# A change to a kernel

A Trainium2 kernel in Tile. Each change is traced through the code before it is run; then its result is given, and at the end why.

## The inputs

From the reference program:

~~~python
D_MODEL = 1024
BATCH = 1
SEQ = 1024
DEPTH = 2
RW_HEAD = 64
RW_WIDTH = D_MODEL // 2
RW_HEADS = RW_WIDTH // RW_HEAD
RW_DECAY_LORA = 64
RW_AAA_LORA = 64
RW_GATE_LORA = 128
RW_GN_EPS = 64e-5
RW_IN = 3 * RW_WIDTH + RW_DECAY_LORA + RW_AAA_LORA + RW_GATE_LORA
GLA_HEADS = 4
GLA_DK = 64
GLA_DV = 128
GLA_GATE_LORA = 16
GLA_GATE_TAU = 16.0
GLA_IN = 2 * GLA_HEADS * GLA_DK + 2 * GLA_HEADS * GLA_DV + GLA_GATE_LORA
S5_GROUP = 16
S5_WIDTH = D_MODEL // 2
S5_GROUPS = S5_WIDTH // S5_GROUP
S5_STATE = 64
HG_DK = 128
HG_WIDTH = D_MODEL // 2
HG_HEADS = HG_WIDTH // HG_DK
HG_DV = HG_WIDTH // HG_HEADS
CD_IN = S5_WIDTH + 4 * HG_WIDTH
CHUNK = 64
NORM_EPS = 1e-5
MOE_GROUPS = 4
MOE_PER_GROUP = 8
N_EXPERTS = MOE_GROUPS * MOE_PER_GROUP
EXPERT_HIDDEN = 512
TOP_K = 2
MOE_BLOCK = 128
DN_ALPHA = (2.0 * DEPTH) ** 0.25
DN_BETA = (8.0 * DEPTH) ** -0.25
N_EVEN = (DEPTH + 1) // 2
N_ODD = DEPTH // 2
kernel_name = "hybrid_rwkv7_gla_s5_hgrn2_hmoe_deepnorm"
~~~

The reference program's inputs, by name, type and shape:

~~~text
x: float32 [1, 1024, 1024]
ab_w_in: float32 [1, 1024, 3344]
rw_mu: float32 [1, 1792]
rw_w0: float32 [1, 512]
rw_w2: float32 [1, 64, 512]
rw_a0: float32 [1, 512]
rw_a2: float32 [1, 64, 512]
rw_g2: float32 [1, 128, 512]
rw_k_k: float32 [1, 512]
rw_k_a: float32 [1, 512]
rw_r_k: float32 [1, 8, 64]
rw_gn_g: float32 [1, 512]
rw_gn_b: float32 [1, 512]
gla_gk_w2: float32 [1, 16, 256]
gla_gk_b: float32 [1, 256]
gla_norm_g: float32 [1, 128]
ab_w_out: float32 [1, 1024, 1024]
cd_w_in: float32 [1, 1024, 2560]
s5_a_re: float32 [1, 32, 64]
s5_a_im: float32 [1, 32, 64]
s5_log_dt: float32 [1, 32]
s5_b_re: float32 [1, 32, 64, 16]
s5_b_im: float32 [1, 32, 64, 16]
s5_c_re: float32 [1, 32, 16, 64]
s5_c_im: float32 [1, 32, 16, 64]
s5_d: float32 [1, 512]
s5_glu_w: float32 [1, 512, 512]
s5_glu_b: float32 [1, 512]
hg_lb: float32 [2, 512]
hg_norm_g: float32 [1, 128]
cd_w_out: float32 [1, 1024, 1024]
ln1_g: float32 [2, 1024]
ln1_b: float32 [2, 1024]
moe_wg: float32 [2, 1024, 4]
moe_bg: float32 [2, 4]
moe_we: float32 [2, 4, 1024, 8]
moe_be: float32 [2, 4, 8]
moe_w1: float32 [2, 32, 1024, 512]
moe_w3: float32 [2, 32, 1024, 512]
moe_w2: float32 [2, 32, 512, 1024]
ln2_g: float32 [2, 1024]
ln2_b: float32 [2, 1024]
~~~

## The kernel

This version passes the check below. Parts that the changes do not touch are left out, as marked.

~~~python
import math
from contextlib import ExitStack
import concourse.bass as bass
import concourse.tile as tile
from concourse import mybir
from concourse.bass import ds
F32 = mybir.dt.float32
F32R = mybir.dt.float32r
F16 = mybir.dt.float16
I32 = mybir.dt.int32
U8 = mybir.dt.uint8
AF = mybir.ActivationFunctionType
OP = mybir.AluOpType
AX = mybir.AxisListType
PSUM = bass.MemoryType.PSUM
DRAM = bass.MemoryType.DRAM
T = 1024
D = 1024
NT = 8
KT = 8
ALPHA = 4.0 ** 0.25
EPS = 1e-5
# ... lines 23 to 29 stand in the diff
        self.ctx, self.tc, self.nc = ctx, tc, tc.nc
        self.a = args
# ... lines 32 to 37 stand in the diff
    def dump(self, name, ap):
        if name in self.dbg:
            self.nc.sync.dma_start(self.dbg[name], ap)
    def setup(self):
        nc, c = self.nc, self.const
        self.jp = self.iota(c, "jp", [[1, 128]], mult=-1)
        self.ident = c.tile([128, 128], F32, name="ident")
        nc.vector.tensor_scalar(self.ident, self.jp, 0.0, None, op0=OP.is_equal)
        self.onecol = c.tile([128, 1], F32, name="onecol")
        nc.vector.memset(self.onecol, 1.0)
        self.jf = self.iota(c, "jf", [[1, 128]])
        p = self.iota(c, "pcol", [[0, 1]], mult=1)
        self.pdiv, fl = {}, c.tile([128, 7], F32, name="pdiv")
        for i, s in enumerate((1, 2, 4, 8, 16, 32, 64)):
            self.pdiv[s] = fl[:, i:i + 1]
            nc.vector.tensor_scalar(fl[:, i:i + 1], p, 1.0 / s, -0.5 + 0.5 / s, op0=OP.mult, op1=OP.add)
        self.round_(fl)
        self.p64 = c.tile([128, 1], F32, name="p64")
        nc.vector.scalar_tensor_tensor(self.p64, self.pdiv[64], -64.0, p, op0=OP.mult, op1=OP.add)
    def iota(self, pool, name, pattern, base=0, mult=0):
        t = pool.tile([128] + [n for _, n in pattern], F32, name=name)
        self.nc.gpsimd.iota(t, pattern=pattern, base=base, channel_multiplier=mult, allow_small_or_imprecise_dtypes=True)
        return t
    def store(self, dst, src):
        self.nc.gpsimd.dma_start(dst, src)
    def round_(self, x):
        for m in (12582912.0, -12582912.0):
            self.nc.vector.tensor_scalar(x, x, m, None, op0=OP.add)
    def floordiv(self, pool, src, s, shape, name):
        m = pool.tile(shape, F32, name=name)
        self.nc.vector.tensor_scalar(m, src, 1.0 / s, -0.5 + 0.5 / s, op0=OP.mult, op1=OP.add)
        self.round_(m)
        return m
# ... lines 71 to 80 stand in the diff
        raw = self.const.tile([n, 128], F32, name=name + "_r")
        for r, c0, v in rows:
            if v.shape[0] >= 128:
                m = v.shape[0] // 128
                nc.sync.dma_start(raw[r:r + m, :], v.rearrange("(r c) -> r c", c=128))
            else:
                nc.sync.dma_start(raw[r:r + 1, c0:c0 + v.shape[0]], v.rearrange("(r c) -> r c", r=1))
        pt = self.bank("iv")
        nc.tensor.transpose(pt[:, :n], raw[:n, :], self.ident[:n, :n])
        col = self.const.tile([128, n], F32, name=name)
        nc.vector.tensor_copy(col, pt[:, :n])
        return col
    def load_hT(self, hi, lo, src_dram, n, at=0):
        nc = self.nc
        for i in range(4):
            if i < 2 or "Q" not in self.place:
                x = self.wpool.tile([128, D], F32, tag="wraw128", bufs=2, name="xrow")
            else:
                x = self.work("Q", (128, 8, 3, 64), bufs=2).rearrange("p a b c -> p (a b c)")[:, :D]
            t0 = 512 * n + 128 * i
            nc.sync.dma_start(x, src_dram[t0:t0 + 128, :])
            self.hT_tile(hi, lo, x, at + 128 * i)
    def wload(self, pool, w, segs, width=128, bufs=2):
        nc = self.nc
        raw = pool.tile([128, KT, width], F32, tag=f"wraw{width}", bufs=bufs, name="wraw")
        wr = w.rearrange("(k p) c -> p k c", p=128)
        for c0, n, at in segs:
            nc.sync.dma_start(raw[:, :, at:at + n], wr[:, :, c0:c0 + n])
        hi = pool.tile([128, KT, width], F32R, tag=f"whi{width}", bufs=bufs, name="whi")
        lo = pool.tile([128, KT, width], F32R, tag=f"wlo{width}", bufs=bufs, name="wlo")
        self.split(hi, lo, raw, nc.gpsimd)
        return hi, lo
    def pj(self):
        return self.bank("pj")
    def proj_T(self, w, hT, n=0):
        nc = self.nc
        wh, wl = w
        xh, xl = (x[:, :, 512 * n:512 * n + 512] for x in hT)
        dst = self.pj()
        for k in range(KT):
            nc.tensor.matmul(dst, wh[:, k, :], xh[:, k, :], start=(k == 0), stop=False)
            nc.tensor.matmul(dst, wh[:, k, :], xl[:, k, :], start=False, stop=False)
            nc.tensor.matmul(dst, wl[:, k, :], xh[:, k, :], start=False, stop=(k == KT - 1))
        return dst
    def mm1(self, lhsT, rhs, tag="pp"):
        p = self.bank(tag)
        self.nc.tensor.matmul(p, lhsT, rhs, start=True, stop=True)
        return p
    def sigmoid(self, dst, src, bias=None):
        nc = self.nc
        if bias is None:
            nc.vector.tensor_scalar(dst, src, -43.0, None, op0=OP.max)
        else:
            nc.vector.tensor_scalar(dst, src, bias, -43.0, op0=OP.add, op1=OP.max)
# ... lines 135 to 137 left out
    def rwkv_consts(self, pool):
        nc = self.nc
        def mask(name, col, x, op, n=64):
            m = pool.tile([128, n], F32, name=name)
            nc.vector.tensor_scalar(m, x if len(x.shape) == 2 else x.rearrange("p a b c -> p (a b c)"), col, None, op0=op)
            return m
        with self.tc.tile_pool(name="rwc", bufs=1, reuse_waits="tile") as tmp:
# ... lines 145 to 151 left out
            for s in (1, 2, 4, 8, 16, 32):
                it = self.iota(tmp, f"it{s}", [[2, 32 // s], [-1000 if s == 1 else 1000, 2], [0, s]],
                               base=1000 if s == 1 else 0)
                rows = tmp.tile([128, 1], F32, name=f"rows{s}")
                nc.vector.scalar_tensor_tensor(rows, self.pdiv[64], -64.0 / s, self.pdiv[s], op0=OP.mult, op1=OP.add)
                if s > 1:
                    nc.vector.tensor_scalar(rows, rows, -1.0, None, op0=OP.add)
                self.lev[s] = mask(f"lev{s}", rows, it, OP.is_equal)
# ... lines 160 to 162 left out
    def shift_mix(self, p, n, i, dst):
        nc = self.nc
        mu, omu, prev = self.rk["C"][:, i:i + 1], self.rk["omu"][:, i:i + 1], self.rk["prev"][:, i:i + 1]
        nc.scalar.activation(dst, p, AF.Copy, scale=omu)
# ... lines 167 to 171 left out
    def rwkv_setup(self):
        nc, a = self.nc, self.a
        mu = a["rw_mu"][0]
        rows = [(0, 0, mu[0:512]), (4, 0, mu[512:576]), (4, 64, mu[1600:1664]), (5, 0, mu[576:1088]),
# ... lines 176 to 178 left out
        C = self.params("rwp", rows)
        cst = self.cpool
        def col(name, src, m, b):
            t = cst.tile([128, src.shape[1]], F32, name=name)
            nc.vector.tensor_scalar(t, src, m, b, op0=OP.mult, op1=OP.add)
            return t
# ... lines 185 to 193 left out
        S = cst.tile([128, 4, 64], F32, name="rwS")
        nc.vector.memset(S, 0.0)
        self.rk = dict(C=C, omu=col("omu", C[:, 0:14], -1.0, 1.0), oka=col("oka", C[:, 26:30], -1.0, 1.0),
# ... lines 197 to 199 left out
    def rwkv(self, n, hT, ydram, early):
# ... lines 201 to 204 left out
        p = self.proj_T(early.pop(0), hT)
# ... lines 206 to 212 left out
        p = self.proj_T(early.pop(0), hT)
        self.shift_mix(p, n, 13, sgl)
        self.sigmoid(sgl, sgl)
        for pr in range(4):
            m = []
            for name, c0, mi in (("k", 576, 5), ("r", 0, 0), ("v", 1088, 9)):
                p = self.proj_T(self.wload(self.wpool, w_in, [(c0 + pr * 128, 128, 0)]), hT)
                t = self.work(name, bufs=3)
                self.shift_mix(p, n, mi + pr, t)
                m.append(t)
# ... lines 223 to 225 left out
    def work(self, name, shape=(128, 512), bufs=1):
        tag, bufs = self.tags.get(name, (name, bufs))
        return self.place.get(tag, self.mpool).tile(list(shape), F32, tag=tag, bufs=bufs, name=name)
    def rwkv_half(self, pr, n, k, r_, v, wlal, sgl, ydram):
        nc, K, work = self.nc, self.rk, self.work
        C, lora = K["C"], K["lora"]
        cs = slice(pr * 128, (pr + 1) * 128)
        ts = slice(512 * n, 512 * n + 512)
        H = (slice(0, 64), slice(64, 128))
        def col(i):
            return C[:, i + pr:i + pr + 1]
# ... lines 237 to 240 left out
        self.sigmoid(sg, p, bias=col(14))
        cum = work("cum")
        nc.vector.tensor_tensor_scan(cum, self.cmask.rearrange("p c t -> p (c t)"), sg, 0.0, op0=OP.mult, op1=OP.add)
        P = work("P")
# ... lines 245 to 251 left out
        self.sigmoid(av, p, bias=col(18))
        sq = work("tmp", bufs=2)
        nc.scalar.activation(sq, k, AF.Square, scale=col(22))
# ... lines 255 to 260 left out
        nc.vector.scalar_tensor_tensor(kk, k, col(22), inv, op0=OP.mult, op1=OP.mult)
        t1 = work("tmp", bufs=2)
        nc.vector.tensor_scalar(t1, av, col(26), K["oka"][:, pr:pr + 1], op0=OP.mult, op1=OP.add)
# ... lines 264 to 275 left out
        nc.vector.scalar_tensor_tensor(r_, r_, col(30), k, op0=OP.mult, op1=OP.mult)
# ... lines 277 to 287 left out
        def piv():
            return self.bank("iv").rearrange("p (a b) -> p a b", b=64)
# ... lines 290 to 292 left out
        for c in range(8):
            nc.tensor.matmul(pv[64:128, c, :], vd[0:64, c, :], self.ident[0:64, 0:64], start=True, stop=True)
            nc.tensor.matmul(pv[0:64, c, :], vd[64:128, c, :], self.ident[64:128, 64:128], start=True, stop=True)
        nc.scalar.activation(UV[64:128, :, 0, :], pv[64:128], AF.Copy)
        nc.scalar.activation(UV[0:64, :, 1, :], pv[0:64], AF.Copy)
        nc.gpsimd.tensor_copy(SV[64:128, 0:8, 0, :], UV[64:128, :, 0, :])
        nc.gpsimd.tensor_copy(SV[0:64, 0:8, 1, :], UV[0:64, :, 1, :])
        for h in range(2):
            pv = piv()
            for c in range(8):
                nc.tensor.transpose(pv[:, c, :], BK[H[h], c, :, :], self.ident[H[h], H[h]])
            nc.scalar.activation(BT[:, h], pv, AF.Copy)
        ml = self.m_lt[:, None, :].to_broadcast([128, 4, 64])
        me = self.m_le[:, None, :].to_broadcast([128, 4, 64])
        for h in range(2):
            r, rk = H[h], H[1 - h]
            for g in range(2):
# ... lines 310 to 313 left out
                s = slice(4 * g, 4 * g + 4)
# ... lines 315 to 336 left out
        py = self.bank("y", (128, 8, 64))
        for c in range(8):
            pg = self.bank("ch", (128, 64))
            for h in range(2):
                nc.tensor.matmul(pg[H[h]], Q[:, c, 2 * h, :], SV[:, c, h, :], start=True, stop=True)
            G = work("G", (128, 64), bufs=2)
            nc.scalar.activation(G, pg, AF.Copy)
            pu = self.bank("ch", (128, 64))
# ... lines 345 to 347 left out
            nc.scalar.activation(UV[64:128, c, 1, :], pu[64:128], AF.Copy)
            if c < 7 or n == 0:
                pS = self.bank("ch", (128, 64))
# ... lines 351 to 356 left out
            for h in range(2):
                r = H[h]
                nc.tensor.matmul(py[r, c, :], UV[:, c, h, :], R2[:, h, c, :], start=True, stop=False)
                nc.tensor.matmul(py[r, c, :], SV[r, c, h, :], Q[r, c, 1, :], start=False, stop=True)
        y = work("y")
        nc.scalar.activation(y, py.rearrange("p c t -> p (c t)"), AF.Copy)
        p = self.mm1(self.blk, y, "po")
# ... lines 364 to 366 left out
        p = self.mm1(self.blk, sq, "po")
# ... lines 368 to 371 left out
        nc.vector.tensor_scalar(y, y, col(34), col(38), op0=OP.mult, op1=OP.add)
        nc.vector.tensor_tensor(y, y, bon, op=OP.add)
        p = self.mm1(lora[:, 1, cs], sgl, "po")
        nc.vector.tensor_tensor(y, y, p, op=OP.mult)
        self.store(ydram[pr, :, ts], y)
    def gla_consts(self, pool):
        nc = self.nc
        self.glev = {}
        with self.tc.tile_pool(name="glc", bufs=1, reuse_waits="tile") as tmp:
# ... lines 381 to 389 left out
    def token_major(self, src, name, bufs=2):
        nc = self.nc
        p = self.bank("iv", (128, 4, 128))
        for c in range(4):
            nc.tensor.transpose(p[:, c, :], src[:, 128 * c:128 * c + 128], self.ident)
        t = self.work(name, (128, 4, 128), bufs=bufs)
        nc.scalar.activation(t, p, AF.Copy)
        return t
    def gla_core(self, n, q, k, f, heads, S, norm_g, store):
# ... lines 399 to 402 left out
        d, at = f, 0
        for s in (0, 1, 2, 4, 8, 16, 32, 64):
            L, R = (k if s < 2 else Ke), Q if s else q
            for i, (r, _, _, _) in enumerate(heads):
                p = self.bank("iv", (128, 4, 128))
# ... lines 408 to 444 left out
        for c in range(4):
            src = S if c == 0 else St[:, c - 1, :]
            nc.vector.scalar_tensor_tensor(St[:, c, :], src, d[:, c:c + 1], pS[:, c, :], op0=OP.mult, op1=OP.add)
        for i, (r, V, gate, row) in enumerate(heads):
            po = self.bank("y", (128, 4, 128))
            for c in range(4):
                cc = slice(128 * c, 128 * c + 128)
                nc.tensor.matmul(po[:, c, :], S[r, :] if c == 0 else St[r, c - 1, :], Q[r, cc], start=True, stop=False)
                nc.tensor.matmul(po[:, c, :], V[:, c, :], SC[i][:, c, :], start=False, stop=True)
            o = work("go", bufs=2)
            nc.scalar.activation(o, po.rearrange("p c t -> p (c t)"), AF.Copy)
            sq = work("ptmp")
            nc.scalar.activation(sq, o, AF.Square)
            p = self.mm1(self.ones, sq, "po")
# ... lines 459 to 469 left out
    def gla_setup(self):
# ... lines 471 to 473 left out
        w2 = cst.tile([32, 256], F32, name="gkw2")
        nc.sync.dma_start(w2[0:16, :], a["gla_gk_w2"][0])
        nc.sync.dma_start(w2[16:32, :], a["gla_gk_w2"][0])
        raw = cst.tile([128, KT, 16], F32, name="gkraw")
        nc.sync.dma_start(raw, a["ab_w_in"][0].rearrange("(k p) c -> p k c", p=128)[:, :, 2816:2832])
        w = cst.tile([128, KT, 80], F32R, name="gkw")
        nc.vector.memset(w.bitcast(F32), 0.0)
        self.split(w[:, :, 0:16], w[:, :, 16:32], raw)
        S = cst.tile([128, 2, 128], F32, name="glS")
        nc.vector.memset(S, 0.0)
        self.gl = dict(C=C, w2=w2, w=w, S=S)
    def gla(self, n, hT, ydram, last):
        nc, G, work = self.nc, self.gl, self.work
        w_in = self.a["ab_w_in"][0]
        p = self.pj()
        for k in range(KT):
            for x in hT:
                nc.tensor.matmul(p[:80], G["w"][:, k, :], x[:, k, :], start=(k == 0 and x is hT[0]),
                                 stop=(k == KT - 1 and x is hT[1]))
        low = work("glow", (32, 512), bufs=2)
        nc.scalar.activation(low, p[:32], AF.Copy)
        def proj(c0):
            return self.proj_T(self.wload(self.wpool, w_in, [(c0, 128, 0)]), hT)
# ... lines 497 to 499 left out
        for blk in range(2):
            bc = G["C"][:, blk:blk + 1]
            p = self.mm1(G["w2"][:, 128 * blk:128 * blk + 128], low)
# ... lines 503 to 507 left out
            nc.vector.tensor_tensor(f, f, t, op=OP.subtract)
            nc.scalar.activation(f, f, AF.Exp, scale=1.0 / 16)
            q, k = work("gq"), work(f"gk{blk}")
            nc.scalar.activation(q, proj(1792 + 128 * blk), AF.Copy, scale=0.125)
            nc.scalar.activation(k, proj(2048 + 128 * blk), AF.Copy)
            heads = []
            for h in range(2):
                hh = 2 * blk + h
                vT = work(f"gvT{blk}", bufs=2)
                nc.scalar.activation(vT, proj(2304 + 128 * hh), AF.Copy)
                V = self.token_major(vT, "gV", bufs=4)
                gate = self.silu_gate(proj(2832 + 128 * hh), "ggate", 3)
                heads.append((slice(64 * h, 64 * h + 64), V, gate, 4 + hh))
# ... lines 521 to 523 left out
    RINGS = dict(pj="ab", iv="cd", pp="e", po="f", y="g", ch="h")
    def bank(self, use, shape=(128, 512)):
        ring = self.rings[use]
        self.turn[use] = (self.turn.get(use, -1) + 1) % len(ring)
        return self.ps.tile(list(shape), F32, tag=ring[self.turn[use]], name="b" + use)
    def bcast_row(self, pool, v, name):
        n = v.shape[0]
# ... lines 531 to 533 left out
    def layer_norm(self, pool, r, g, b, out, engine=None):
# ... lines 535 to 546 left out
        (engine or nc.gpsimd).tensor_tensor(out, r, b, op=OP.add)
    def rows(self, ap, i):
        return ap[128 * i:128 * i + 128, :]
    def out_weights(self, l, w_out):
        es = ExitStack()
        pool = es.enter_context(self.tc.tile_pool(name=f"ow{l}", bufs=1, side="right", reuse_waits="tile"))
        raws = [pool.tile([128, D], F32, name=f"oraw{i}") for i in range(4)]
        W = [tuple(pool.tile([128, D], F32R, name=f"wo{x}{k}") for x in "hl") for k in range(KT)]
        for k in range(KT):
            self.nc.sync.dma_start(raws[k % 4], w_out[128 * k:128 * k + 128, :])
            self.split(W[k][0], W[k][1], raws[k % 4], self.nc.gpsimd)
        return es, W
    def out_ln1(self, l, src, ydram, W, hdram, ypool, pool):
        nc, a = self.nc, self.a
        L = self.rpool.tile([128, NT, 36], F32, name="logits")
        def project(i):
            ts = slice(128 * i, 128 * i + 128)
            r = pool.tile([128, D], F32, tag="or", bufs=3, name="or")
            nc.sync.dma_start(r, self.rows(src, i))
            yr = ypool.tile([128, KT, 128], F32, tag="oyr", bufs=2, name="oyr")
            nc.sync.dma_start(yr, ydram.rearrange("k p t -> p k t")[:, :, ts])
            yh = ypool.tile([128, KT, 128], F32R, tag="oyh", bufs=2, name="oyh")
            yl = ypool.tile([128, KT, 128], F32R, tag="oyl", bufs=2, name="oyl")
            self.split(yh, yl, yr)
            for q in range(2):
                ds_ = slice(512 * q, 512 * q + 512)
                p = self.bank("pj")
                for k, (wh, wl) in enumerate(W):
                    nc.tensor.matmul(p, yh[:, k, :], wh[:, ds_], start=(k == 0), stop=False)
                    nc.tensor.matmul(p, yh[:, k, :], wl[:, ds_], start=False, stop=False)
                    nc.tensor.matmul(p, yl[:, k, :], wh[:, ds_], start=False, stop=(k == KT - 1))
                nc.vector.scalar_tensor_tensor(r[:, ds_], r[:, ds_], ALPHA, p, op0=OP.mult, op1=OP.add)
            return r
        def finish(i, h):
            self.layer_norm(pool, h, g, b, h, nc.vector)
            self.store(self.rows(hdram, i), h)
            hT = pool.tile([128, KT, 128], F32, tag="ohT", bufs=2, name="ohT")
            hk = h.rearrange("t (p k) -> t k p", k=KT)
            for q in range(2):
                p = self.bank("ch" if q else "pp").rearrange("p (k t) -> p k t", t=128)
                for k in range(4):
                    nc.tensor.transpose(p[:, k, :], hk[:, 4 * q + k, :], self.ident)
                nc.scalar.activation(hT[:, 4 * q:4 * q + 4, :], p, AF.Copy)
            p = self.bank("pp")
            for k in range(KT):
                nc.tensor.matmul(p[:, :36], hT[:, k, :], wge[:, k, :], start=(k == 0), stop=(k == KT - 1))
            nc.vector.tensor_tensor(L[:, i, :], p[:, :36], bias, op=OP.add)
        for i in range(NT + 1):
            h = project(i) if i < NT else None
            if i == 0:
                g = self.bcast_row(pool, a["ln1_g"][l], "ln1g")
                b = self.bcast_row(pool, a["ln1_b"][l], "ln1b")
                stage = pool.tile([128, KT, 128], F32, tag="ohT", bufs=2, name="wraw").rearrange("p k t -> p (k t)")
                wgr = stage[:, 0:32].rearrange("p (k g) -> p k g", g=4)
                nc.sync.dma_start(wgr, a["moe_wg"][l].rearrange("(p k) g -> p k g", k=KT))
                wer = stage[:, 32:288].rearrange("p (g k e) -> p g k e", g=4, e=8)
                nc.sync.dma_start(wer, a["moe_we"][l].rearrange("g (p k) e -> p g k e", k=KT))
                wge = pool.tile([128, KT, 36], F32, name="wge")
# ... lines 605 to 628 left out
    def first(self, pool, e, mx, shape, name):
        nc = self.nc
        q = pool.tile(shape, F32, name=name)
        c = pool.tile(shape, F32, name=name + "c")
        nc.vector.tensor_tensor(q, e, mx, op=OP.is_equal)
        n = 1
        for x in shape[1:]:
            n *= x
        m = self.smask.rearrange("p i g e -> p (i g) e")[:, :n // shape[-1], :shape[-1]]
        nc.vector.tensor_tensor_scan(c.rearrange("p i e -> p (i e)"), m if shape[-1] < 8 else m.rearrange("p i e -> p (i e)"),
# ... lines 639 to 641 left out
    def route(self, l, L, pool):
        nc = self.nc
        S4, S8 = [128, NT, 4], [128, NT, 8]
        def t(shape, name, dt=F32):
            return pool.tile(list(shape), dt, name=name)
# ... lines 647 to 653 left out
        tt(ec, lc, bc(mx, 4), op=OP.subtract)
# ... lines 655 to 659 left out
        G = self.first4(pool, ec)
# ... lines 661 to 670 left out
        tt(ef, lf, bc(m1, 8), op=OP.subtract)
# ... lines 672 to 684 left out
        for j, H in enumerate((H1, H2)):
# ... lines 686 to 692 left out
        p = self.bank("pj")
        nc.tensor.matmul(p[:, :256], self.upper1, flat(A), start=True, stop=False)
        nc.tensor.matmul(p[:, :256], self.ones16, flat(cA), start=False, stop=True)
        pc = self.bank("iv")
# ... lines 697 to 703 left out
        q = self.floordiv(pool, rank, CAP, S2, "rq")
        V.scalar_tensor_tensor(rank, q, -float(CAP), rank, op0=OP.mult, op1=OP.add)
# ... lines 706 to 710 left out
        oh = t([128, 2 * NT, CAP], "oh", F16)
        for i in range(2 * NT):
            V.tensor_scalar(oh[:, i, :], self.jf16[:, :CAP], rank[:, i:i + 1], None, op0=OP.is_equal)
        gi = self.rpool.tile([CAP, 32 + MORE], I32, name="gi")
        si = self.rpool.tile([CAP, 32 + MORE], I32, name="si")
        def table(rhs, s, tag):
            n = s.stop - s.start
            pt = self.bank(tag)
            for i in range(2 * NT):
                nc.tensor.matmul(pt[:CAP, :n], oh[:, i, :], rhs[:, i, :], start=(i == 0), stop=(i == 2 * NT - 1))
            tab, em, sc = t([CAP, n], "tab" + tag), t([CAP, n], "em" + tag), t([CAP, n], "sc" + tag)
            V.tensor_copy(tab, pt[:CAP, :n])
            V.scalar_tensor_tensor(em, tab, 0.0, self.slotp[:CAP, s], op0=OP.is_equal, op1=OP.mult)
# ... lines 724 to 727 left out
            return V.tensor_copy(si[:, s], sc)
        last = table(rh, slice(0, 32), "y")
        def overflow():
            cnt = t([128, 32], "cnt")
            self.behind(V.tensor_scalar(cnt, pc[:, :32], -1.0, 0.0, op0=OP.add, op1=OP.max), last)
            ov = self.floordiv(pool, cnt, CAP, [128, 32], "ov")
# ... lines 734 to 736 left out
            tt(ob, oc, ov, op=OP.subtract)
# ... lines 738 to 750 left out
            tt(v1, val, v0, op=OP.subtract)
            om, rm = t([128, 2 * NT, MORE], "om", F16), t([128, 2 * NT, MORE], "rm", F16)
            tt(om, self.e32[:, None, 0:MORE].to_broadcast([128, 2 * NT, MORE]), b2(blk, MORE), op=OP.is_equal)
            tt(rm, om, b2(v1, MORE), op=OP.mult)
            table(rm, slice(32, 32 + MORE), "iv")
            return exi
        return gate, gi, si, overflow
    def first4(self, pool, e):
        nc = self.nc
        q = pool.tile([128, NT, 4], F32, name="G")
        n = pool.tile([128, NT], F32, name="Gn")
        nc.vector.tensor_scalar(q, e, 1.0, None, op0=OP.is_ge)
        nc.vector.tensor_scalar(n, q[:, :, 0], -1.0, 1.0, op0=OP.mult, op1=OP.add)
        for i in range(1, 4):
            nc.vector.tensor_tensor(q[:, :, i], q[:, :, i], n, op=OP.mult)
            if i < 3:
                nc.vector.tensor_tensor(n, n, q[:, :, i], op=OP.subtract)
        return q
    def gather(self, gidx, hdram, xg):
        self.nc.gpsimd.indirect_dma_start(out=xg[:CAP, :], out_offset=None, in_=hdram,
                                          in_offset=bass.IndirectOffsetOnAxis(ap=gidx, axis=0), bounds_check=T - 1,
                                          oob_is_err=False)
    def ex_in(self, pool, xg):
        nc = self.nc
# ... lines 775 to 861 stand in the diff
                tc.declare_no_dep(st.ins, s.ins, reason="rows of other slots")
            sc.append(st)
# ... lines 864 to 887 stand in the diff
        W = (a["moe_w1"][l], a["moe_w3"][l], a["moe_w2"][l])
        self.silu_table = self.rawpool = None
        n = nc.values_load(exi[0:1, MORE:MORE + 1], min_val=0, max_val=MORE)
        with tc.For_i(0, n, 1) as i:
            e = nc.values_load(exi[0:1, ds(i, 1)], min_val=0, max_val=31)
# ... lines 893 to 902 stand in the diff
        b = self.bcast_row(pool, a["ln2_b"][l], "ln2b")
        H = {}
        def more():
            if len(H) < NT:
                i = order[len(H)]
                H[i] = pool.tile([128, D], F32, name=f"lnh{i}")
                self.nc.sync.dma_start(H[i], self.rows(hdram, i))
        for _ in range(5):
            more()
        return g, b, H, more
    def combine(self, l, order, pool, loads, gate, ybuf, dst, hook):
        nc, a = self.nc, self.a
        g, b, H, more = loads
        yv = ybuf.rearrange("(j t) d -> j t d", j=2)
        pre = None
        for i in order:
            y = pool.tile([128, 2, D], F32, tag="cy", bufs=3, name="cy")
            nc.sync.dma_start(y, yv.rearrange("j (i p) d -> i p j d", p=128)[i])
            more()
            h = H[i]
            dg = pool.tile([128, 2, 128], F32, tag="cdg", bufs=2, name="cdg")
            for j in range(2):
                ins = nc.scalar.activation(dg[:, j, :], self.ident, AF.Copy, scale=gate[:, j, i:i + 1])
                if pre is None:
                    self.behind(ins, self.last_silu)
                    if l == 0:
                        ins = self.s5_sin(ins)
                    pre = nc.scalar.preload_act_table_set("natural_log_exp_and_others")
                    self.behind(pre, ins)
            for q in range(2):
                s = slice(512 * q, 512 * q + 512)
                p = self.bank("iv")
# ... lines 935 to 937 left out
            with self.tc.issue_after(pre.ins):
                self.layer_norm(pool, h, g, b, h)
            self.store(self.rows(dst, i), h)
            hook(i, h)
    def hT_tile(self, hi, lo, x, at):
        nc = self.nc
        for q in range(2):
            p = self.pj().rearrange("p (k t) -> p k t", t=128)
            for k in range(4):
                kk = 4 * q + k
                nc.tensor.transpose(p[:, k, :], x[:, kk * 128:(kk + 1) * 128], self.ident)
            sl = slice(at, at + 128)
            self.split(hi[:, 4 * q:4 * q + 4, sl], lo[:, 4 * q:4 * q + 4, sl], p)
    def hT_tiles(self, pool):
        return [pool.tile([128, KT, 512], F32R, name="hT_" + x) for x in ("hi", "lo")]
    def tail(self, l, src, ydram, weights, dst, order, hook, begin, after):
        tc = self.tc
        hdram = self.dram.tile([T, D], F32, name=f"hdram{l}")
        ybuf = self.dram.tile([2 * T, D], F32, name=f"ybuf{l}")
        right = lambda n: tc.tile_pool(name=f"{n}{l}", bufs=1, side="right", reuse_waits="tile")
        left = lambda n: tc.tile_pool(name=f"{n}{l}", bufs=1, reuse_waits="tile")
        with left("rp") as self.rpool:
            self.xg = [self.rpool.tile([128, D], F32, name=f"xg{i}") for i in range(3)]
            for x in self.xg:
                self.nc.gpsimd.memset(x, 0.0)
            with ExitStack() as ms:
                with left("raw") as self.rawpool:
                    with weights[0], right("oy") as ypool, right("op") as pool:
                        L = self.out_ln1(l, src, ydram, weights[1], hdram, ypool, pool)
                    self.dump(f"L{l}", L)
                    self.epool = ms.enter_context(right("mw"))
                    pool = ms.enter_context(right("mo"))
                    with right("rt") as rt:
                        gate, gi, si, overflow = self.route(l, L, rt)
                        exi = overflow()
                        for n, x in (("gate", gate), ("gi", gi), ("si", si), ("exi", exi)):
                            self.dump(f"{n}{l}", x)
                    self.silu_table = self.nc.scalar.preload_act_table(AF.Silu)
                    self.behind(self.silu_table, self.last_exp)
                    self.hpool = ms.enter_context(right("hi"))
                    self.moe(l, pool, gi, si, exi, hdram, ybuf)
# ... lines 979 to 981 left out
                self.moe_more(l, pool, gi, si, exi, hdram, ybuf)
            begin()
            with left("cy") as pool:
                self.combine(l, order, pool, loads, gate, ybuf, dst, hook)
                after()
            cb.__exit__(None, None, None)
    def hgrn2_setup(self):
# ... lines 989 to 993 left out
        for i in range(2):
            nc.vector.tensor_tensor(e[:, 4 * i:4 * i + 4], C[:, 4 * i:4 * i + 4], z, op=OP.subtract)
# ... lines 996 to 1002 left out
        nc.vector.tensor_tensor(lb, lb, e[:, 0:4], op=OP.subtract)
        olb = cst.tile([128, 4], F32, name="olb")
        nc.vector.tensor_scalar(olb, lb, -1.0, 1.0, op0=OP.mult, op1=OP.add)
        S = cst.tile([128, 4, 128], F32, name="hgS")
        nc.vector.memset(S, 0.0)
        self.hg = dict(C=C, lb=lb, olb=olb, S=S)
    def hgrn2_head(self, h, n, hT, ydram):
# ... lines 1010 to 1012 left out
        for name, c0 in (("f", 1024), ("q", 512), ("i", 1536), ("gate", 2048)):
            p = self.proj_T(self.wload(self.wpool, w_in, [(c0 + 128 * h, 128, 0)]), hT)
            if name == "f":
# ... lines 1016 to 1020 left out
                k, f = work("hk", bufs=2), work("hf", bufs=2)
# ... lines 1022 to 1025 left out
            elif name == "i":
                vT = work("hvT")
                nc.scalar.activation(vT, p, AF.Copy)
# ... lines 1029 to 1034 left out
        return lambda: self.gla_core(n, q, k, f, [(slice(0, 128), v, gate, None)], H["S"][:, h, :], H["C"][:, 8:9], store)
    def s5_angles(self, pool):
        nc, a = self.nc, self.a
        V, tt = nc.vector, nc.vector.tensor_tensor
        G = 32
        K = self.s5 = {}
        for nm in ("lr", "li", "mag", "co", "si", "m8", "th"):
            K[nm] = pool.tile([128, G], F32, name="s5" + nm)
        lr, li, mag, co, si, m8, th = K.values()
        with self.tc.tile_pool(name="s5a", bufs=1) as tmp:
            ar = tmp.tile([32, 4, 64], F32, name="s5ar")
            for j, nm in enumerate(("s5_a_re", "s5_a_re", "s5_a_im", "s5_a_im")):
                nc.sync.dma_start(ar[:, j, :], a[nm][0])
            p = self.bank("y")
            for j in range(2):
                nc.tensor.transpose(p[:, 32 * j:32 * j + 32], ar[:, 2 * j:2 * j + 2, :].rearrange("g j n -> g (j n)"),
                                    self.ident[0:32, 0:32])
# ... lines 1052 to 1067 left out
    def s5_sin(self, first):
        K = self.s5
        for x, y in (("si", "th"), ("co", "co")):
            ins = self.nc.scalar.activation(K[x], K[y], AF.Sin)
            self.behind(ins, first)
            first = ins
        return ins
    def s5_setup(self, pool):
        nc, a = self.nc, self.a
        V, tt = nc.vector, nc.vector.tensor_tensor
        K = self.s5
        lr, li, mag, co, si = (K[n] for n in ("lr", "li", "mag", "co", "si"))
        G = 32
        P = lambda name, shape, p=pool: p.tile(list(shape), F32, name="s5" + name)
        sg = P("sg", (128, 2))
        for h, (x, y) in enumerate(((1.0, -1.0), (-1.0, 1.0))):
# ... lines 1084 to 1086 left out
        with self.tc.tile_pool(name="s5t", bufs=1, side="right", reuse_waits="tile") as tmp:
            Q = lambda name, shape=(128, G): P(name, shape, tmp)
# ... lines 1089 to 1093 left out
            tt(PI[:, :, 1], mag, si, op=OP.mult)
            t1, t2 = Q("t1", (128, G, 4)), Q("t2", (128, G, 4))
            for n in (1, 2, 4):
                o, f = slice(n + 1, 2 * n + 1), slice(1, n + 1)
# ... lines 1098 to 1100 left out
                tt(PR[:, :, o], t1[:, :, :n], t2[:, :, :n], op=OP.subtract)
# ... lines 1102 to 1117 left out
            tt(zi, zi, x, op=OP.subtract)
            tt(zi, zi, den, op=OP.mult)
            b1, b2 = Q("b1", (128, G, 16)), Q("b2", (128, G, 16))
            for h in range(2):
                hs = slice(64 * h, 64 * h + 64)
# ... lines 1123 to 1137 left out
            for q in range(4):
                cr = Q("cr", (128, 3, 64))
                for j, nm in enumerate(("s5_c_re", "s5_c_im", "s5_c_re")):
                    nc.sync.dma_start(cr[:, j, :], a[nm][0].rearrange("g c n -> (g c) n")[128 * q:128 * q + 128, :])
                p = self.bank("y")
                for j in range(2):
                    nc.tensor.transpose(p[:, 128 * j:128 * j + 128], cr[:, j:j + 2, :].rearrange("p j n -> p (j n)"), self.ident)
                for j, s, nm in ((0, s1, "C1"), (1, s2, "C2")):
                    v = p[:, 128 * j:128 * j + 128].rearrange("p (g c) -> p g c", c=16)
                    gs = slice(8 * q, 8 * q + 8)
                    nc.scalar.activation(C[nm][:, gs, :], v, AF.Copy)
                    V.tensor_scalar(C[nm + "s"][:, gs, :], v, s, None, op0=OP.mult)
            ph = P("ph", (128, 2, G))
            V.tensor_copy(ph[:, 0, :], co)
            V.tensor_scalar(ph[:, 1, :], si, s1, None, op0=OP.mult)
            for _ in range(3):
                self.csquare(ph[:, 0, :], ph[:, 1, :], t1[:, :, 0], t2[:, :, 0])
            co, si = P("co16", (128, G, 16)), P("si16", (128, G, 16))
            V.memset(co[:, :, 0:1], 1.0)
            V.memset(si[:, :, 0:1], 0.0)
            t1, t2 = Q("t4", (128, G, 8)), Q("t5", (128, G, 8))
            phs = [P(f"ph{i}", (128, 2, G)) for i in range(3)]
            for i in range(6):
                if i < 4:
                    self.phases(co, si, ph, t1, t2, 1 << i)
                nx = phs[i - 3] if i >= 3 else Q(f"pq{i}", (128, 2, G))
                V.tensor_copy(nx, ph)
                self.csquare(nx[:, 0, :], nx[:, 1, :], t1[:, :, 0], t2[:, :, 0])
                ph = nx
            K.update(co16=co, si16=si, phs=phs)
# ... lines 1168 to 1173 left out
    def phases(self, co, si, ph, t1, t2, n):
        v_ = self.nc.vector.tensor_tensor
        g = co.shape[1]
        cb, sb = (ph[:, j, :, None].to_broadcast([128, g, n]) for j in range(2))
        a, d = slice(0, n), slice(n, 2 * n)
        v_(t1[:, :, :n], co[:, :, a], cb, op=OP.mult)
        v_(t2[:, :, :n], si[:, :, a], sb, op=OP.mult)
        v_(co[:, :, d], t1[:, :, :n], t2[:, :, :n], op=OP.subtract)
        v_(t1[:, :, :n], co[:, :, a], sb, op=OP.mult)
        v_(t2[:, :, :n], si[:, :, a], cb, op=OP.mult)
        v_(si[:, :, d], t1[:, :, :n], t2[:, :, :n], op=OP.add)
    def csquare(self, c, s, t1, t2):
# ... lines 1186 to 1189 left out
        nc.vector.tensor_tensor(c, t1, t2, op=OP.subtract)
    def s5_input(self, n, hT, udram):
        nc = self.nc
        for o in range(4):
            w = self.early.pop(0) if self.early else self.wload(self.wpool, self.a["cd_w_in"][0], [(128 * o, 128, 0)])
            p = self.proj_T(w, hT)
            uT = self.work("hvT")
            nc.scalar.activation(uT, p, AF.Copy)
            u = self.token_major(uT, "hV")
            self.store(udram.rearrange("(i p) c -> p i c", p=128)[:, 4 * n:4 * n + 4, 128 * o:128 * o + 128], u)
    def s5_block(self, b, pool, udram, y_tm):
        nc, K = self.nc, self.s5
        gs = slice(4 * b, 4 * b + 4)
        g_, v_ = nc.gpsimd.tensor_tensor, nc.vector.tensor_tensor
        W = lambda name, shape=(128, 4, 128), bufs=1: pool.tile(list(shape), F32, tag="s" + name, bufs=bufs, name="s" + name)
        tmp = W("tmp", (128, 4, 9, 16))
# ... lines 1206 to 1213 left out
        BA = W("BA", (128, 4, 8, 16))
        prod(BA, K["B1"], K["PR"][:, gs, 0:8], K["B2"], K["PIs"][:, gs, 0:8], OP.add, 8, rev=True)
        CA = W("CA", (128, 4, 9, 16), bufs=2)
        prod(CA, K["C1s"], K["PR"][:, gs, :], K["C2"], K["PI"][:, gs, :], OP.subtract, 9)
        V2 = W("V2", (128, 4, 8, 16), bufs=2)
        prod(V2, K["C2s"], K["PR"][:, gs, 1:9], K["C1"], K["PI"][:, gs, 1:9], OP.subtract, 8)
        co, si = W("co"), W("si")
        t1, t2 = W("t1", (128, 4, 64)), W("t2", (128, 4, 64))
        nc.scalar.activation(co[:, :, :16], K["co16"][:, gs], AF.Copy)
        nc.scalar.activation(si[:, :, :16], K["si16"][:, gs], AF.Copy)
        for i, n in enumerate((16, 32, 64)):
            self.phases(co, si, K["phs"][i][:, :, gs], t1, t2, n)
        p = self.bank("pp").rearrange("p (g c) -> p g c", c=128)
        for j in range(4):
            nc.tensor.transpose(p[:, j, :], BA[:, j].rearrange("p t c -> p (t c)"), self.ident)
        Wt = W("W", (128, 4, 192))
# ... lines 1230 to 1262 left out
        H = X2
# ... lines 1264 to 1285 left out
    def s5_glu(self, pool, y_tm, ydram):
# ... lines 1287 to 1290 left out
        wh = pool.tile([128, 4, 512], F32R, name="gwh")
        wl = pool.tile([128, 4, 512], F32R, name="gwl")
# ... lines 1293 to 1380 left out
    def run(self):
# ... lines 1382 to 1384 left out
        with tc.issue_after(pre.ins):
# ... lines 1386 to 1389 left out
            pool = lambda l: hp.enter_context(tc.tile_pool(name=f"hT{l}", bufs=1, side="right", reuse_waits="tile"))
# ... lines 1391 to 1395 left out
        hT, rows = [], {}
# ... lines 1397 to 1404 left out
        def after():
# ... lines 1406 to 1435 left out
~~~

## The check

Each version is built for the chip and then run in the instruction-level simulator with its race detector on. The run must end, and the outputs must be finite and agree with the reference within bounds. A version can fail by a data race, a semaphore race, a deadlock, NaN or inf, wrong values, a read of memory that it has not written, or a refusal by the build. The simulator fills memory that was never written with NaN and refuses most reads of bytes that still belong to an earlier tile. Tile gives a tile its slot at its first write; tiles of one tag take their slots in the order in which the code first writes them, while other ready work may be reordered; a deadlock over slots is found when the kernel is built. The race detector takes semaphore waits and drains, with what follows from them, as order. Queue order serves between TensorE's matmuls and transposes, except in the row-tile case below; on another engine it does not order a compute instruction's write after an earlier compute instruction's read, whatever the distance. It also counts as data races, when nothing orders them, two engines on one PSUM bank and 32-partition quadrant, reads included; two matmuls from different row tiles of one tiling mode into one bank and quadrant; and two Pool instructions in which different Q7 cores both read or both write the same 16 partitions, the cores being counted from each operand's start partition. Most reads of SBUF or PSUM bytes last written under another tensor's name are refused, padding included.

## Change 1, to the kernel above

~~~diff
--- before.py
+++ after.py
@@ -23,7 +23,7 @@
 GN_EPS = 64e-5
 EC = math.exp(-0.5)
 CAP = 96
-RAW, RAW2, HL = 6, 5, 8
+RAW, RAW2, HI, HI2 = 3, 10, 6, 6
 MORE = 2 * T // (CAP + 1)
 class Kern:
     def __init__(self, ctx, tc, args, out, dbg=None):
@@ -32,6 +32,7 @@
         self.out = out
         self.rings, self.turn = dict(self.RINGS), {}
         self.dbg = dbg or {}
+        self.kept = None
         self.const = ctx.enter_context(tc.tile_pool(name="const", bufs=1))
         self.dram = ctx.enter_context(tc.tile_pool(name="scratch", bufs=1, space=DRAM))
         self.ps = ctx.enter_context(tc.tile_pool(name="ps", bufs=1, space=PSUM))
@@ -71,10 +72,17 @@
     def behind(self, ins, first):
         self.tc.add_manual_dep(ins.ins, first.ins.name, mybir.DependencyInfo(mybir.DependencyClass.NoSync, mybir.DependencyReason.DATA),
                                reason="activation table")
+    def keep(self, ins):
+        if self.kept is not None:
+            e = ins.ins.engine
+            if e in self.kept:
+                self.behind(ins, self.kept[e])
+            self.kept[e] = ins
+        return ins
     def split(self, hi, lo, src, lo_engine=None):
         nc = self.nc
-        nc.scalar.activation(hi, src, AF.Copy)
-        (lo_engine or nc.vector).tensor_tensor(lo, src, hi.bitcast(F32), op=OP.subtract)
+        self.keep(nc.scalar.activation(hi, src, AF.Copy))
+        self.keep((lo_engine or nc.vector).tensor_tensor(lo, src, hi.bitcast(F32), op=OP.subtract))
     def params(self, name, rows):
         nc = self.nc
         n = max(r + (1 if v.shape[0] < 128 else v.shape[0] // 128) for r, _, v in rows)
@@ -775,87 +783,77 @@
         xh = pool.tile([128, KT, CAP], F32R, tag="xh", bufs=2, name="xh")
         xl = pool.tile([128, KT, CAP], F32R, tag="xl", bufs=2, name="xl")
         xk = xg[:CAP].rearrange("t (p k) -> t k p", k=KT)
-        for q in range(2):
-            p = self.bank("y" if q else "ch")[:, :4 * CAP].rearrange("p (k t) -> p k t", t=CAP)
-            for k in range(4):
-                nc.tensor.transpose(p[:, k, :], xk[:, 4 * q + k, :], self.ident[:CAP, :CAP])
-            s = slice(4 * q, 4 * q + 4)
-            self.split(xh[:, s], xl[:, s], p)
-        return xh, xl
-    def ex_up(self, x, w1, w3):
-        nc = self.nc
+        ps = [self.bank(b)[:, :4 * CAP].rearrange("p (k t) -> p k t", t=CAP) for b in ("ch", "y")]
+        for k in range(KT):
+            self.keep(nc.tensor.transpose(ps[k // 4][:, k % 4, :], xk[:, k, :], self.ident[:CAP, :CAP]))
+        def parts():
+            for q, p in enumerate(ps):
+                s = slice(4 * q, 4 * q + 4)
+                self.split(xh[:, s], xl[:, s], p)
+        return (xh, xl), parts
+    def ex_up(self, x, p, z, w):
         xh, xl = x
-        ph = []
-        for w, tag in ((w1, "pj"), (w3, "iv")):
-            p = self.bank(tag)[:CAP]
-            for k in range(KT):
-                wh, wl = w(k)
-                nc.tensor.matmul(p, xh[:, k, :], wh, start=(k == 0), stop=False)
-                nc.tensor.matmul(p, xh[:, k, :], wl, start=False, stop=False)
-                nc.tensor.matmul(p, xl[:, k, :], wh, start=False, stop=(k == KT - 1))
-            ph.append(p)
-        return ph
-    def ex_hid(self, pool, ph):
-        nc = self.nc
+        for k in (2 * z, 2 * z + 1):
+            wh, wl = w(k % 2)
+            self.keep(self.nc.tensor.matmul(p, xh[:, k, :], wh, start=(k == 0), stop=False))
+            self.keep(self.nc.tensor.matmul(p, xh[:, k, :], wl, start=False, stop=False))
+            self.keep(self.nc.tensor.matmul(p, xl[:, k, :], wh, start=False, stop=(k == KT - 1)))
+    def ex_silu(self, p):
         hid = self.hpool.tile([CAP, 512], F32, tag="hid", bufs=2, name="hid")
-        silu = nc.scalar.activation(hid, ph[0], AF.Silu)
+        silu = self.keep(self.nc.scalar.activation(hid, p, AF.Silu))
         if self.silu_table is not None:
             self.behind(silu, self.silu_table)
             self.last_silu = silu
-        nc.vector.tensor_tensor(hid, hid, ph[1], op=OP.mult)
+        return hid
+    def ex_mult(self, hid, p):
+        self.keep(self.nc.vector.tensor_tensor(hid, hid, p, op=OP.mult))
+    def ex_hid(self, hid):
         hh = self.hpool.tile([128, 4, CAP], F32R, tag="hh", bufs=2, name="hh")
         hl = self.hpool.tile([128, 4, CAP], F32R, tag="hl", bufs=2, name="hl")
-        p = self.bank("ch")[:, :4 * CAP].rearrange("p (k t) -> p k t", t=CAP)
+        p = self.bank("iv")[:, :4 * CAP].rearrange("p (k t) -> p k t", t=CAP)
         hk = hid.rearrange("t (p k) -> t k p", k=4)
         for k in range(4):
-            nc.tensor.transpose(p[:, k, :], hk[:, k, :], self.ident[:CAP, :CAP])
-        self.split(hh, hl, p)
-        return hh, hl
-    def ex_down(self, pool, h, w2, sidx, ybuf):
-        nc = self.nc
+            self.keep(self.nc.tensor.transpose(p[:, k, :], hk[:, k, :], self.ident[:CAP, :CAP]))
+        return (hh, hl), lambda: self.split(hh, hl, p)
+    def ex_down(self, h, py, k, w):
         hh, hl = h
+        wh, wl = w(0)
+        for q in range(2):
+            s = slice(512 * q, 512 * q + 512)
+            self.keep(self.nc.tensor.matmul(py[q], hh[:, k, :], wh[:, s], start=(k == 0), stop=False))
+            self.keep(self.nc.tensor.matmul(py[q], hh[:, k, :], wl[:, s], start=False, stop=False))
+            self.keep(self.nc.tensor.matmul(py[q], hl[:, k, :], wh[:, s], start=False, stop=(k == 3)))
+    def ex_out(self, py, sidx, ybuf):
+        nc = self.nc
         y = self.hpool.tile([CAP, D], F32, tag="yo", bufs=2, name="yo")
-        py = [self.bank("pp")[:CAP], self.bank("po")[:CAP]]
-        for k in range(4):
-            wh, wl = w2(k)
-            for q in range(2):
-                s = slice(512 * q, 512 * q + 512)
-                nc.tensor.matmul(py[q], hh[:, k, :], wh[:, s], start=(k == 0), stop=False)
-                nc.tensor.matmul(py[q], hh[:, k, :], wl[:, s], start=False, stop=False)
-                nc.tensor.matmul(py[q], hl[:, k, :], wh[:, s], start=False, stop=(k == 3))
         for q in range(2):
-            nc.scalar.activation(y[:, 512 * q:512 * q + 512], py[q], AF.Copy)
+            self.keep(nc.scalar.activation(y[:, 512 * q:512 * q + 512], py[q], AF.Copy))
         return nc.gpsimd.indirect_dma_start(out=ybuf, out_offset=bass.IndirectOffsetOnAxis(ap=sidx, axis=0), in_=y,
                                             in_offset=None, bounds_check=2 * T - 1, oob_is_err=False)
-    def expert_weights(self, pool, w1, w3, w2):
-        nc = self.nc
-        out = []
-        for w, kt in ((w1, 8), (w3, 8), (w2, 4)):
-            n = w.shape[-1]
-            v = w.rearrange("(p k) f -> p k f", k=kt)
-            parts = []
-            for q in range(2):
-                i = self.npiece = self.npiece + 1
-                if i % (RAW + RAW2) < RAW and self.rawpool is not None:
-                    raw = self.rawpool.tile([128, 2048], F32, tag="raw", bufs=RAW, name="raw")
-                else:
-                    raw = self.epool.tile([128, 2048], F32, tag="raw2", bufs=RAW2, name="raw2")
-                raw = raw.rearrange("p (k f) -> p k f", f=n)
-                m = kt // 2
-                nc.sync.dma_start(raw, v[:, q * m:q * m + m, :])
-                m //= 2
-                for z in range(2):
-                    hi = self.epool.tile([128, 1024], F32R, tag="mhi", bufs=HL, name="mhi").rearrange("p (k f) -> p k f", f=n)
-                    lo = self.epool.tile([128, 1024], F32R, tag="mlo", bufs=HL, name="mlo").rearrange("p (k f) -> p k f", f=n)
-                    self.split(hi, lo, raw[:, z * m:z * m + m, :], nc.gpsimd if self.npiece in self.lo_pool else None)
-                    parts.append((hi, lo))
-            out.append(lambda k, parts=parts, m=m: tuple(x[:, k % m, :] for x in parts[k // m]))
-        return out
+    def w_load(self, w, q):
+        kt, n = w.shape[0] // 128, w.shape[1]
+        i = self.npiece = self.npiece + 1
+        if i % (RAW + RAW2) < RAW and self.rawpool is not None:
+            raw = self.rawpool.tile([128, 2048], F32R, tag="raw", bufs=RAW, name="raw")
+        else:
+            raw = self.epool.tile([128, 2048], F32R, tag="raw2", bufs=RAW2, name="raw2")
+        m = kt // 2
+        self.nc.sync.dma_start(raw.rearrange("p (k f) -> p k f", f=n),
+                               w.bitcast(F32R).rearrange("(p k) f -> p k f", k=kt)[:, q * m:q * m + m, :])
+        return raw
+    def w_split(self, raw, z, n):
+        j = self.nquarter = self.nquarter + 1
+        if j % (HI + HI2) < HI and self.rawpool is not None:
+            hi = self.rawpool.tile([128, 1024], F32R, tag="mhi", bufs=HI, name="mhi")
+        else:
+            hi = self.epool.tile([128, 1024], F32R, tag="mhi2", bufs=HI2, name="mhi2")
+        lo = raw[:, 1024 * z:1024 * z + 1024]
+        self.split(hi, lo, lo.bitcast(F32))
+        return lambda k: (hi[:, n * k:n * k + n], lo[:, n * k:n * k + n])
     def moe(self, l, pool, gi, si, exi, hdram, ybuf):
         nc, tc, a = self.nc, self.tc, self.a
         W = (a["moe_w1"][l], a["moe_w3"][l], a["moe_w2"][l])
-        self.npiece = -1
-        self.lo_pool = range(4)
+        self.npiece = self.nquarter = -1
         sc = []
         def scatter(st):
             for s in sc:
@@ -864,24 +862,59 @@
         def col(x, e):
             return x[:, e:e + 1]
         NE = 32
-        w, x, hid = {}, {}, {}
-        w[0] = self.expert_weights(pool, *(m[0] for m in W))
+        seq = [W[i][e - (i == 2)] for e in range(NE + 1) for i in range(3) if 0 <= e - (i == 2) < NE]
+        halves = [(w, q) for w in seq for q in range(2)]
+        raws, parts = {}, {}
+        def load(i):
+            if i < len(halves):
+                raws[i] = self.w_load(*halves[i])
+        def cut(j):
+            if j < 2 * len(halves):
+                parts[j] = self.w_split(raws[j // 2], j % 2, halves[j // 2][0].shape[1])
+        for i in range(RAW + RAW2):
+            load(i)
+        for j in range(HI + HI2):
+            cut(j)
         for e in range(2):
             self.gather(col(gi, e), hdram, self.xg[e])
-        x[0] = self.ex_in(pool, self.xg[0])
+        x, more = self.ex_in(pool, self.xg[0])
+        more()
+        self.kept = {}
+        at = 0
+        hT = hT_parts = None
         for e in range(NE + 1):
-            if e + 1 < NE:
-                w[e + 1] = self.expert_weights(pool, *(m[e + 1] for m in W))
             if e + 2 < NE:
                 self.gather(col(gi, e + 2), hdram, self.xg[(e + 2) % 3])
+            rows, h = x, hT
             if e < NE:
-                ph = self.ex_up(x[e], w[e][0], w[e][1])
-            if e + 1 < NE:
-                x[e + 1] = self.ex_in(pool, self.xg[(e + 1) % 3])
+                ph = [self.bank("pj")[:CAP], self.bank("iv")[:CAP]]
             if e:
-                scatter(self.ex_down(pool, hid[e - 1], w[e - 1][2], col(si, e - 1), ybuf))
-            if e < NE:
-                hid[e] = self.ex_hid(pool, ph)
+                py = [self.bank("pp")[:CAP], self.bank("po")[:CAP]]
+            for i in range(0 if e < NE else 8, 12 if e else 8):
+                after = []
+                if i < 8:
+                    self.ex_up(rows, ph[i // 4], i % 4, parts.pop(at))
+                else:
+                    self.ex_down(h, py, i - 8, parts.pop(at))
+                if e < NE and i == 7:
+                    self.ex_mult(hid, ph[1])
+                if i == (8 if e else 7) and e + 1 < NE:
+                    x, more = self.ex_in(pool, self.xg[(e + 1) % 3])
+                    after.append(more)
+                if i == (10 if e else 7) and e < NE:
+                    hT, more = self.ex_hid(hid)
+                    after.append(more)
+                cut(at + HI + HI2)
+                if at % 2:
+                    load(at // 2 + RAW + RAW2)
+                at += 1
+                for f in after:
+                    f()
+                if e < NE and i == 3:
+                    hid = self.ex_silu(ph[0])
+            if e:
+                scatter(self.ex_out(py, col(si, e - 1), ybuf))
+        self.kept = None
         self.scatters = sc
     def moe_more(self, l, pool, gi, si, exi, hdram, ybuf):
         nc, tc, a = self.nc, self.tc, self.a
@@ -893,10 +926,23 @@
             ix = pool.tile([CAP, 2], I32, tag="ovix", bufs=1, name="ovix")
             nc.vector.tensor_copy(ix[:, 0:1], gi[:, ds(i + 32, 1)])
             nc.vector.tensor_copy(ix[:, 1:2], si[:, ds(i + 32, 1)])
-            w1, w3, w2 = self.expert_weights(pool, *(m[ds(e, 1)].rearrange("o a b -> (o a) b") for m in W))
+            ws = [m[ds(e, 1)].rearrange("o a b -> (o a) b") for m in W]
+            raws = [[self.w_load(w, q) for q in range(2)] for w in ws]
             self.gather(ix[:, 0:1], hdram, self.xg[0])
-            ph = self.ex_up(self.ex_in(pool, self.xg[0]), w1, w3)
-            self.ex_down(pool, self.ex_hid(pool, ph), w2, ix[:, 1:2], ybuf)
+            x, more = self.ex_in(pool, self.xg[0])
+            more()
+            ph = [self.bank("pj")[:CAP], self.bank("iv")[:CAP]]
+            for w in range(2):
+                for z in range(4):
+                    self.ex_up(x, ph[w], z, self.w_split(raws[w][z // 2], z % 2, 512))
+            hid = self.ex_silu(ph[0])
+            self.ex_mult(hid, ph[1])
+            h, more = self.ex_hid(hid)
+            more()
+            py = [self.bank("pp")[:CAP], self.bank("po")[:CAP]]
+            for z in range(4):
+                self.ex_down(h, py, z, self.w_split(raws[2][z // 2], z % 2, 1024))
+            self.ex_out(py, ix[:, 1:2], ybuf)
     def combine_loads(self, l, order, pool, hdram):
         a = self.a
         g = self.bcast_row(pool, a["ln2_g"][l], "ln2g")
~~~

### Trace

1. Inventory, in diff order.
 - Constants: `RAW, RAW2, HI, HI2 = 3, 10, 6, 6`; `HL` goes.
 - `self.kept = None`, and `keep`, which chains each kept instruction to the previous kept one on its engine. `split` now keeps both of its instructions.
 - `ex_in`: banks "ch" and "y" taken together, eight transposes, and the split deferred in `parts`.
 - `ex_up`/`ex_down` work per weight quarter; `ex_silu`, `ex_mult`, `ex_hid` (bank "iv" instead of "ch") and `ex_out` are separate.
 - `expert_weights` is replaced by `w_load` (raw tiles now F32R, tags raw and raw2, DMA on `nc.sync`) and `w_split` (tags mhi and mhi2; lo written in place over raw).
 - `moe`: a flat stream of halves and quarters. `moe_more`: the same helpers with whole lists.

2. Space per partition. Before: rawpool 6 x 8192 = 49152 bytes; epool 5 x 8192 + 8 x 4096 + 8 x 4096 = 106496. After: rawpool 3 x 8192 + 6 x 4096 = 49152; epool 10 x 8192 + 6 x 4096 = 106496. Both pools are unchanged in size, so space is not the fault.

3. Stream count. `seq` has W1[0], W3[0] at e=0, then W1, W3, W2[e-1] for e=1..31, then W2[31] at e=32: 2 + 93 + 1 = 96 weights, 192 halves, 384 quarters. The loop runs `range(0, 8)` at e=0, `range(0, 12)` for 31 trips, and `range(8, 12)` at e=32: 8 + 372 + 4 = 384. `parts.pop(at)` therefore meets the right weight on every trip.

4. Shapes. W1 is [1024, 512]: kt=8, n=512, a half is four k slices (2048 elements), and a quarter is two, read as `w(k % 2)`. W2 is [512, 1024]: kt=4, n=1024, a quarter is one slice, read as `w(0)` with k = i-8. The offsets 1024*z match the flat layout of `raw.rearrange("p (k f) -> p k f", f=n)`.

5. Do the rings close on themselves? Initially halves 0..12 fill 13 raw slots and quarters 0..11 fill 12 hi slots.
 - At at=0, after `ex_up` reads quarter 0, `cut(12)` needs hi slot 12 % 12 = 0, already read, and half 6, loaded.
 - At at=1, `load(13)` takes slot 0, whose quarters 0 and 1 have both been consumed.
 - Middle, at=100: cut(112) uses half 56; the loads by then reach half 62.
 - Last, at=383: `cut(395)` and `load(204)` are out of range and skipped.
 The slots are released by code that comes earlier, so no cycle appears there.

6. Does `keep` tie a knot? Each chain follows program order on one engine. At e=0, i=7 the PE order is up-matmuls, `ex_in` transposes, `ex_hid` transposes. The last need `ex_mult`, which needs Silu on `ph[0]`, kept after trip i=3's split. All of these stand earlier in the code. The deferred splits on ACT and DVE follow `cut(at + 12)`, whose data are loads issued long before. Every edge runs from earlier code to later code; no cycle is seen.

7. PSUM. "iv" is ring "cd", two banks. `ph[1]` takes one and `ex_hid` the other; the next `ph[1]` returns to the first, which `ex_mult` has read by then. "ch" is h, "y" is g, "pp" is e, "po" is f: distinct. `ex_out` reads py before the next expert's first `ex_down`. Tile orders the bank's re-use. Nothing collides.

8. First reads. `x` comes from `ex_in` with `more()` before the loop. `hT` is set at e=0, i=7 and taken as `h` at e=1. `hid` is set at i=3 before `ex_mult` at i=7. At i=10 the new `hT` does not disturb `h`, since hh/hl have two buffers. `xg[(e+2)%3]` was last read by the `ex_in` for expert e-1, written earlier. No unwritten read follows.

9. In-place lo: `lo = raw[:, 1024*z : 1024*z+1024]`, and `self.split(hi, lo, lo.bitcast(F32))`. ACT reads raw into hi; DVE then computes lo = raw - hi over the same addresses, element for element, and depends on hi through its second operand. Both inputs and the output are in SBUF from partition 0. That is a legal two-input subtract, and ACT's read is ordered before DVE's write by the hi dependency.

10. Operand legality of the new DMA. The old load was `nc.sync.dma_start(raw, v[...])` with raw F32 and v F32. The new one is `self.nc.sync.dma_start(raw.rearrange(...), w.bitcast(F32R).rearrange(...)[...])` with raw `F32R`. Does the equal dtype on both sides make this a plain copy? The Trainium skill, in DMA: Bandwidth & Descriptors, says that a float32r source is read as float32, so that a float32r destination always counts as a cast, and that casting during DMA is allowed only from GpSimd. The bitcast on the source therefore does not cancel it. `nc.sync` is the hardware generator, and the same page says this split is enforced at build time.

11. Is there an exempting line? The destination is `raw.rearrange("p (k f) -> p k f", f=n)`, with no `bitcast(F32)` on it; both branches of `w_load` allocate `F32R`. Elsewhere in the printed kernel every sync load lands in F32 (`wraw`, `oraw`, `gkraw`, `xrow`), and F32R tiles are filled only by compute engines. The first offending call is `load(0)` in `moe`, on every path, before any runtime branch.

12. The rest, briefly. `moe_more` has six loads in ten raw2 slots and twenty quarters through six mhi2 slots, each consumed before re-use; `self.kept` is None again there. Its loads carry the same F32R destination. Whether an unprinted line still uses `HL` or `expert_weights` cannot be told.

13. Weighing. Stream, slots, banks and order hold up under hand execution. The one certain fault is the float32r destination of a DMA issued from `nc.sync`: a cast on a queue that may not cast, met while the kernel is being built and independent of schedule. The forecast is a refusal by the build at the first `w_load`; the remaining doubt is whether the builder's check sees two F32R sides as equal.

Verdict before the run: the build refuses it (chance of passing: 14 in 100).

### Result

The version was refused by the build.

~~~text
ValueError: only gpsimd can initiate dmas that cast (dtypes that differ, or float32r to float32r), but attempted to cast in_=AP(tensor=DRamTensorHandle(name='in_moe_w1_dram', shape=VecI64([2, 32, 1024, 512]), dtype=dt.float32r, base_partition=0, manual_sbuf_range=None, manual_base_name=None, donated_from=None), offset=0, ap=[[4096, 128], [512, 4], [1, 512]], const_val=None, runtime_checks=(), dep_tracking_offset=None) to out=AP(tensor=Tile(name='raw_8337', shape=VecI64([128, 2048]), dtype=dt.float32r, base_partition=0, manual_sbuf_range=None, manual_base_name=None, donated_from=None), offset=0, ap=[[2048, 128], [512, 4], [1, 512]], const_val=None, runtime_checks=(), dep_tracking_offset=None)
  line 1024, in tail: self.moe(l, pool, gi, si, exi, hdram, ybuf)
  line 875, in moe: load(i)
  line 870, in load: raws[i] = self.w_load(*halves[i])
  line 841, in w_load: self.nc.sync.dma_start(raw.rearrange("p (k f) -> p k f", f=n),
~~~

## Trying a fix

Step 10 already found this fault. The message's `in_moe_w1_dram` and `raw_8337`, both `dt.float32r`, are the two operands of the `nc.sync` load in `w_load`, the only printed DMA so typed. Both must be viewed as F32; `moe_more` shares the line.

~~~diff
--- before.py
+++ after.py
@@ -839,6 +839,6 @@
             raw = self.epool.tile([128, 2048], F32R, tag="raw2", bufs=RAW2, name="raw2")
         m = kt // 2
-        self.nc.sync.dma_start(raw.rearrange("p (k f) -> p k f", f=n),
-                               w.bitcast(F32R).rearrange("(p k) f -> p k f", k=kt)[:, q * m:q * m + m, :])
+        self.nc.sync.dma_start(raw.bitcast(F32).rearrange("p (k f) -> p k f", f=n),
+                               w.rearrange("(p k) f -> p k f", k=kt)[:, q * m:q * m + m, :])
         return raw
     def w_split(self, raw, z, n):
~~~

Both sides become float32, so the load is a plain copy that `nc.sync` may start. Tile sizes, slots and addresses stay the same. `w_split` still reads the bytes as F32 and writes lo as F32R before any matmul. The risk is a build check on F32R operands that objects to the earlier F32 write, though `gkw` is also written through `bitcast(F32)`. A fault in the new slot rotation or the `keep` chains could also have been hidden. Chance of passing: 77 in 100.

The patched version was refused by the build.

~~~text
DOES NOT COMPILE: [INTERNAL_ERROR] [NCC_INLA001] Unhandled exception with message: === BIR verification failed ===
Reason: Instruction output is consumed by FP32r matmult I-8427 but is not rounded to FP32r
Instruction: I-8338
Opcode: DMACopy
Instruction Source: (DMACopy: I-8338)Source Kernel "kernel:"File "kernel.py",line 841
Output index: 0
Argument AP:
Access Pattern: [[2048,128],[1,2048]]
Offset: 0
Memory Location: {raw_8337}@SB<0,40800>(128x8192)#Internal DebugInfo: <raw_8337||[128, 2048]>
[cut]
~~~

### A second try, on top of the first

The dtype refusal is gone; another fault now shows, and the first patch cannot cure it. DMACopy I-8338, from line 841, writes `raw_8337` as F32. `w_split` then puts lo over the same bytes, and FP32r matmul I-8427 reads that location, so the verifier likely counts the load among its producers although the subtract overwrites it. An F32R load from gpsimd would be a cast, likely losing the low bits that lo must hold. A repair has to keep DMA-written bytes out of FP32r matmuls: raw becomes F32 and lo a separate F32R tile. Space is the price. With 3, 8, 3, 5, rawpool takes 3 x 8192 + 6 x 4096 = 49152 bytes and epool 8 x 8192 + 10 x 4096 = 106496, as before. `moe_more` uses both helpers.

~~~diff
--- before.py
+++ after.py
@@ -24,5 +24,5 @@
 EC = math.exp(-0.5)
 CAP = 96
-RAW, RAW2, HI, HI2 = 3, 10, 6, 6
+RAW, RAW2, HI, HI2 = 3, 8, 3, 5
 MORE = 2 * T // (CAP + 1)
 class Kern:
@@ -835,9 +835,9 @@
         i = self.npiece = self.npiece + 1
         if i % (RAW + RAW2) < RAW and self.rawpool is not None:
-            raw = self.rawpool.tile([128, 2048], F32R, tag="raw", bufs=RAW, name="raw")
+            raw = self.rawpool.tile([128, 2048], F32, tag="raw", bufs=RAW, name="raw")
         else:
-            raw = self.epool.tile([128, 2048], F32R, tag="raw2", bufs=RAW2, name="raw2")
+            raw = self.epool.tile([128, 2048], F32, tag="raw2", bufs=RAW2, name="raw2")
         m = kt // 2
-        self.nc.sync.dma_start(raw.bitcast(F32).rearrange("p (k f) -> p k f", f=n),
+        self.nc.sync.dma_start(raw.rearrange("p (k f) -> p k f", f=n),
                                w.rearrange("(p k) f -> p k f", k=kt)[:, q * m:q * m + m, :])
         return raw
@@ -846,8 +846,9 @@
         if j % (HI + HI2) < HI and self.rawpool is not None:
             hi = self.rawpool.tile([128, 1024], F32R, tag="mhi", bufs=HI, name="mhi")
+            lo = self.rawpool.tile([128, 1024], F32R, tag="mlo", bufs=HI, name="mlo")
         else:
             hi = self.epool.tile([128, 1024], F32R, tag="mhi2", bufs=HI2, name="mhi2")
-        lo = raw[:, 1024 * z:1024 * z + 1024]
-        self.split(hi, lo, lo.bitcast(F32))
+            lo = self.epool.tile([128, 1024], F32R, tag="mlo2", bufs=HI2, name="mlo2")
+        self.split(hi, lo, raw[:, 1024 * z:1024 * z + 1024])
         return lambda k: (hi[:, n * k:n * k + n], lo[:, n * k:n * k + n])
     def moe(self, l, pool, gi, si, exi, hdram, ybuf):
~~~

No DMA writes a location that an FP32r matmul reads; hi and lo come only from ACT and DVE with F32R outputs. Quarter at + 8 takes the slot of quarter at, whose matmuls stand earlier, and half i + 11 takes a raw slot already split, so the `keep` chains still run forward. `moe_more` fits six loads in eight raw2 slots. What remains is a fault in the new order, such as a race, that no run has reached yet. Chance of passing: 83 in 100.

The patched version passed the check.

The run confirms the patched version in the simulator; it was not run on a chip. The patch cures both faults: both sides of the load are F32, and no FP32r matmul reads a tile that a DMA writes. It gives up the in-place `lo`, two of 13 raw slots and four of 12 quarter slots. `load` could now be moved: it still stands after the matmuls of the half whose slot it takes, though that slot is free once both of its quarters are split. No run tested the counts alone.

## Why change 1 failed

The first rule is that only gpsimd may start a DMA that casts, float32r to float32r included. The Trainium skill's page on DMA gives it too: a float32r source is read as float32, so a float32r destination always casts.

A plain F32 copy into `raw` does not round, and the verifier refused it even though `split` writes `lo` over those bytes before the matmul. With `lo` in place, the F32 load and the matmul operand share one tile, and curing the first fault alone brings out the second.

Before the change both rules were kept: `raw` was F32 on both sides of its load and was read by `split` alone, and the matmul operands `mhi` and `mlo` were F32R tiles of their own, written by compute engines.

On a chip. The build refuses this version, so no program exists and nothing reaches a chip.

The trace in hindsight. Steps 10 and 11 decided it and hold, and the first refusal settles the doubt in step 13 about "two F32R sides". Step 9 looked at engine order and operand placement only; it missed that an in-place `lo` makes the DMA-written tile an FP32r matmul operand, which the second refusal shows.

Step 12 is false in "twenty quarters": `moe_more` makes 2 x 4 for `w1` and `w3` plus 4 for `w2`, 12 in all. The other counts hold: 49152 and 106496 bytes, 96 weights, 192 halves, 384 quarters. The patched version defines neither `HL` nor `expert_weights` and passes, so no line that the build executes still uses them. It passes with 11 raw slots and 8 quarter slots; step 5's rings of 13 and 12 were never run.

To carry over. When a change retypes a DMA destination as float32r, check which engine issues the DMA: a bitcast that makes both sides float32r still counts as a cast, which only gpsimd may start. Check also what reads the tile: in this build an F32 load into a tile that an FP32r matmul reads was refused as not rounded, even with a compute write over it in between.
